# Two adaLN-modulated transformer layers with top-64 indexed and causal attention

A Trainium2 kernel in Tile, and a series of changes to it. Each change is traced through the code, then its result is given.

The kernel runs two transformer layers over 256 tokens: attention, then a gated feed-forward, each scaled, shifted and gated by columns of `modraw`. `load_split` brings each chunk of the projection and feed-forward weights into a `raw` tile and splits it into `hi` and `lo`, and `Group` or `TokenGroup` accumulates three products of the halves in PSUM. The `modraw` columns other than parts 0 and 1 of layer 0 come from queued `ada_tile` and `ada_row_tile` entries, which, after the first three, `tick` releases behind weight loads at `Pace.rate`. `cross` joins one sub-layer to the next: `Tail` sums squares and adds the branch to `x`, `unit` normalises and transposes 256 columns, and the next two groups start on them. Data dependencies order the engines, the `bufs` of each tag limit the tiles in flight, and `issue_after` fixes only the order of instructions on one engine.

## The inputs

The reference program's inputs, by name, type and shape:

~~~text
x: float32 [1, 256, 2048]
c: float32 [1, 2048]
positions: int32 [1, 256]
a_w_in: float32 [1, 2048, 4176]
a_w_o: float32 [1, 2048, 2048]
b_w_in: float32 [1, 2048, 6144]
b_w_o: float32 [1, 2048, 2048]
ada_w: float32 [2, 2048, 12288]
ada_b: float32 [2, 12288]
norm_g: float32 [2, 4, 2048]
ffn_w_in: float32 [2, 2048, 11264]
ffn_w_out: float32 [2, 5632, 2048]
~~~

## The kernel

This version passes the check below.

~~~python
from contextlib import ExitStack
from functools import cached_property
import numpy as np
import concourse.bass as bass
import concourse.tile as tile
from concourse import mybir
F32 = mybir.dt.float32
F32R = mybir.dt.float32r
I32 = mybir.dt.int32
AF = mybir.ActivationFunctionType
ALU = mybir.AluOpType
AX = mybir.AxisListType
D = 2048
S = 256
P = 128
KT = D // P
DEPTH = 2
N_HEADS = 16
HD = 128
ROT = 32
KV = 4
IH = 16
ID = 64
IROT = 16
TOPK = 64
DFF = 5632
FT = DFF // P
CUTS = (0, 8, 15, 22)
EPS = 1e-6
APART = 4
WARM = 10
THETA = 500000.0
QSCALE = float(HD ** -0.5)
ISCALE = float(IH ** -0.5 * ID ** -0.5)
NEG = -3.0e38
RS = 9.0 / 64.0
GONE = -3.4e38
TWO_PI_HI = 6.28125
TWO_PI_MID = float(np.float32(2 * np.pi - 6.28125).view(np.uint32).__and__(np.uint32(0xFFFFE000)).view(np.float32))
TWO_PI_LO = float(np.float32(2 * np.pi - 6.28125 - TWO_PI_MID))
INV_2PI = float(np.float32(1.0 / (2 * np.pi)))
ROUND_MAGIC = 12582912.0
PI_SAFE = 3.1415925
def trunk(ctx, tc, xT, xn, c, c_cols, pos, consts, mod_b, gains, ada, ada_rows, a_small, a_in, a_o, b_in, b_o, f_in, f_out, out):
    nc = tc.nc
    V, A, T, G = nc.vector, nc.scalar, nc.tensor, nc.gpsimd
    one = ctx.enter_context(tc.tile_pool(name="one", bufs=1))
    blk = ctx.enter_context(tc.tile_pool(name="blk", bufs=20))
    wp = ctx.enter_context(tc.tile_pool(name="wp", bufs=4))
    tmp = ctx.enter_context(tc.tile_pool(name="tmp", bufs=4))
    sm = ctx.enter_context(tc.tile_pool(name="sm", bufs=3))
    psum = ctx.enter_context(tc.tile_pool(name="psum", bufs=5, space=bass.MemoryType.PSUM))
    dram = ctx.enter_context(tc.tile_pool(name="dram", bufs=1, space=bass.MemoryType.DRAM))
    psum_a = ctx.enter_context(tc.tile_pool(name="psum_a", bufs=3, space=bass.MemoryType.PSUM))
    def big(dt=F32, shape=(P, 2, 512)):
        return blk.tile(list(shape), dt, tag="blk", name="blk")
    def t2(shape=(P, 2, 256), dt=F32):
        return tmp.tile(list(shape), dt, tag="t2", name="t2")
    def t1(w=S):
        return tmp.tile([P, w], F32, tag="t1", bufs=8, name="t1")
    def soft(shape):
        return tmp.tile(shape, F32, tag="soft", bufs=3, name="soft")
    def bank():
        return psum_a.tile([P, 512], F32, tag="bank", name="bank")
    def acc():
        return psum.tile([P, 512], F32, tag="acc", name="acc")
    c_b = one.tile([P, D], F32, name="c_b")
    c_row = wp.tile([P, D], F32, tag="ada", bufs=2, name="ada")
    nc.sync.dma_start(c_row[0:1, :], c)
    ones_m = one.tile([P, P], F32, name="ones_m")
    V.memset(ones_m, 1.0 / D)
    x_tile = one.tile([P, KT * S], F32, name="x")
    x = x_tile.rearrange("p (k s) -> p k s", k=KT)
    x_tok = x_tile.rearrange("p (t d) -> p t d", t=2)
    for j in range(0, KT, 4):
        nc.sync.dma_start(x[:, j:j + 4, :], xT[:, j:j + 4, :])
    for i in range(4):
        cb = acc()
        T.matmul(cb, ones_m[0:1, :], c_row[0:1, 512 * i:512 * i + 512], start=True, stop=True)
        A.activation(c_b[:, 512 * i:512 * i + 512], cb, AF.Silu, scale=float(D))
    modraw = one.tile([P, DEPTH * 6 * KT], F32, name="modraw")
    modlate = one.tile([P, 2 * KT], F32, name="modlate")
    def small_inputs():
        modb = one.tile([P, DEPTH * 6 * KT], F32, name="modb")
        nc.sync.dma_start(modb, mod_b)
        gain = one.tile([P, DEPTH * 4 * KT], F32, name="gain")
        nc.sync.dma_start(gain, gains)
        cst = one.tile([P, 4], F32, name="cst")
        nc.sync.dma_start(cst, consts)
        c_col = one.tile([P, KT], F32, name="c_col")
        nc.sync.dma_start(c_col, c_cols)
        A.activation(c_col, c_col, AF.Silu)
        return modb, gain, cst, c_col
    jp = t2((P, P))
    G.iota(jp, pattern=[[1, P]], base=0, channel_multiplier=-1, allow_small_or_imprecise_dtypes=True)
    ident = one.tile([P, P], F32, name="ident")
    V.tensor_scalar(ident, jp, 0.0, None, op0=ALU.is_equal)
    scaled_ident = one.tile([P, P], F32, name="scaled_ident")
    V.tensor_scalar(scaled_ident, ident, RS, None, op0=ALU.mult)
    tri1 = one.tile([P, S], F32, name="tri1")
    V.memset(tri1[:, :P], 0.0)
    tri = tri1[:, P:]
    V.tensor_scalar(tri, jp, 0.0, NEG, op0=ALU.is_gt, op1=ALU.mult)
    def rope_tables(col, cos_t, sin_t):
        posi = tmp.tile([P, S], I32, tag="t2", name="posi")
        nc.sync.dma_start(posi, pos.to_broadcast([P, S]))
        ang = t2((P, S))
        V.tensor_copy(ang, posi)
        V.tensor_scalar(ang, ang, cst[:, col:col + 1], None, op0=ALU.mult)
        n = t2((P, S))
        V.tensor_scalar(n, ang, INV_2PI, ROUND_MAGIC, op0=ALU.mult, op1=ALU.add)
        V.tensor_scalar(n, n, ROUND_MAGIC, None, op0=ALU.subtract)
        for part in (TWO_PI_HI, TWO_PI_MID, TWO_PI_LO):
            V.scalar_tensor_tensor(ang, n, -part, ang, op0=ALU.mult, op1=ALU.add)
        V.tensor_scalar(ang, ang, PI_SAFE, -PI_SAFE, op0=ALU.min, op1=ALU.max)
        A.activation(sin_t, ang, AF.Sin)
        A.activation(n, ang, AF.Sin, scale=0.5)
        V.tensor_mul(n, n, n)
        V.tensor_scalar(cos_t, n, -2.0, 1.0, op0=ALU.mult, op1=ALU.add)
        V.tensor_scalar(sin_t, sin_t, cst[:, col + 1:col + 2], None, op0=ALU.mult)
    def mod_col(layer, part, j):
        i = (layer * 6 + part) * KT + j
        return slice(i, i + 1)
    def ada_tile(layer, part, j):
        w = wp.tile([P, D], F32, tag="ada", bufs=2, name="ada")
        nc.sync.dma_start(w, ada[layer, part * KT + j])
        V.scalar_tensor_tensor(w, w, 1.0, c_b, op0=ALU.mult, op1=ALU.mult,
                               accum_out=modraw[:, mod_col(layer, part, j)])
    def ada_halves(part, j):
        for i, sums in enumerate((modraw, modlate)):
            w = big(F32, (P, D // 2))
            nc.sync.dma_start(w, ada[0, part * KT + j, :, i * (D // 2):(i + 1) * (D // 2)])
            V.scalar_tensor_tensor(w, w, 1.0, c_b[:, i * (D // 2):(i + 1) * (D // 2)], op0=ALU.mult, op1=ALU.mult,
                                   accum_out=sums[:, mod_col(0, part, j)])
    row_bank = []
    def ada_row_tile(layer, part, k):
        w = wp.tile([P, D], F32, tag="ada", bufs=2, name="ada")
        nc.sync.dma_start(w, ada_rows[k])
        if k == 0:
            row_bank.append(acc())
        b = row_bank[-1]
        for q in range(4):
            T.matmul(b[32 * q:32 * q + 32, :], c_col[:, k:k + 1].to_broadcast([P, 32]), w[:, 512 * q:512 * q + 512],
                     start=k == 0, stop=k == KT - 1, tile_position=(0, 32 * q))
        if k < KT - 1:
            return
        rows = t2((P, 512))
        A.activation(rows, b, AF.Copy)
        tb = bank()
        for i in range(4):
            T.transpose(tb[:, i * P:(i + 1) * P], rows[:, i * P:(i + 1) * P], ident)
        i = (layer * 6 + part) * KT
        V.tensor_copy(modraw[:, i:i + KT].rearrange("p (q i) -> p q i", q=4),
                      tb.rearrange("p (i q z) -> p q i z", i=4, q=4)[:, :, :, 0])
    class Pace:
        queue = []
        rate = 0.0
        due = 0.0
        ahead = False
        held = False
    def ada_steps(n):
        for _ in range(min(n, len(Pace.queue))):
            fn, *args = Pace.queue.pop(0)
            fn(*args)
    def pace(parts, rate):
        assert not Pace.queue, len(Pace.queue)
        Pace.queue = [(ada_tile, layer_, p, j) for layer_, p in parts for j in range(KT)]
        Pace.rate, Pace.due = rate, 0.0
    def tick(dma):
        Pace.due += Pace.rate
        while Pace.due >= 1.0 and Pace.queue:
            Pace.due -= 1.0
            with tc.issue_after(dma.ins):
                ada_steps(1)
    def cols(t, layer, part, per):
        i = (layer * per + part) * KT
        return t[:, i:i + KT]
    def scale_cols(layer, part, norm):
        out = sm.tile([P, KT], F32, tag="cols", name="cols", bufs=8)
        V.tensor_add(out, cols(modraw, layer, part, 6), cols(modb, layer, part, 6))
        V.scalar_tensor_tensor(out, out, 1.0, cols(gain, layer, norm, 4), op0=ALU.add, op1=ALU.mult)
        return out
    def shift_cols(layer, part):
        out = sm.tile([P, KT], F32, tag="cols", name="cols", bufs=8)
        V.tensor_add(out, cols(modraw, layer, part, 6), cols(modb, layer, part, 6))
        return out
    def gate_cols(layer, part, norm):
        out = sm.tile([P, KT], F32, tag="cols", name="cols", bufs=8)
        V.tensor_add(out, cols(modraw, layer, part, 6), cols(modb, layer, part, 6))
        V.tensor_mul(out, out, cols(gain, layer, norm, 4))
        return out
    def row_of(col):
        b = bank()
        T.transpose(b[:KT, :P], col, ident)
        sb = sm.tile([KT, P], F32, tag="row", name="row", bufs=1)
        A.activation(sb, b[:KT, :P], AF.Copy, scale=RS)
        d = dram.tile([1, D], F32, tag="row", name="row_d", bufs=2)
        nc.sync.dma_start(d.rearrange("o (k p) -> (o k) p", p=P), sb)
        halves = [big(F32, (P, D // 2)) for _ in range(2)]
        for i, half in enumerate(halves):
            nc.sync.dma_start(half, d[:, i * (D // 2):(i + 1) * (D // 2)].to_broadcast([P, D // 2]))
        return [halves[g // 2][:, 512 * (g % 2):512 * (g % 2) + 512] for g in range(4)]
    def split(dst_hi, dst_lo, src):
        return A.activation(dst_hi, src, AF.Copy), V.tensor_sub(dst_lo, src, dst_hi)
    def load_split(src, kk, width, own=None, after=None):
        raw = wp.tile([P, kk, width], F32, tag="raw", bufs=5, name="raw")
        dma = nc.sync.dma_start(raw, src)
        if own == "blk":
            hi, lo = (big(F32R, (P, kk, width)) for _ in range(2))
        elif own == "ada":
            both = wp.tile([P, 2, kk, width], F32R, tag="ada", bufs=2, name="ada")
            hi, lo = both[:, 0], both[:, 1]
        else:
            hi = wp.tile([P, kk, width], F32R, tag="hi", bufs=4, name="hi")
            lo = wp.tile([P, kk, width], F32R, tag="lo", bufs=4, name="lo")
        if after:
            with tc.issue_after(after[0].ins):
                A.activation(hi, raw, AF.Copy)
            with tc.issue_after(after[1].ins):
                V.tensor_sub(lo, raw, hi)
        elif Pace.ahead:
            with tc.high_priority(offset=100):
                split(hi, lo, raw)
        else:
            split(hi, lo, raw)
        if not Pace.held:
            tick(dma)
        return hi, lo
    class Group:
        def __init__(self, srcs, kk, widths, hs, half=False, new=acc, lone=False):
            self.srcs, self.kk, self.widths, self.hs, self.half = srcs, kk, widths, hs, half
            self.lone = lone
            if half and lone:
                self.acc = [new()[:, :S] for _ in widths]
            elif half:
                self.banks = [new() for _ in widths[::2]]
                self.acc = [self.banks[i // 2][:w, (i % 2) * S:(i % 2 + 1) * S] for i, w in enumerate(widths)]
            else:
                self.acc = [new() for _ in widths]
            self.nk = kk * len(srcs)
        def part(self, i, fs, hi, lo):
            def each():
                for f in fs:
                    o = sum(self.widths[:f])
                    for r in range(self.kk):
                        k = i * self.kk + r
                        yield f, self.acc[f], self.widths[f], k, self.hs(k), hi[:, r, o:o + self.widths[f]], lo[:, r, o:o + self.widths[f]]
            def wide(ends):
                for f, a, w, k, h, w_hi, _ in each():
                    if (k == self.nk - 1) == ends:
                        T.matmul(a[:w, :], w_hi, h, start=k == 0, stop=k == self.nk - 1)
            if self.half:
                for f, a, w, k, h, w_hi, w_lo in each():
                    first = k == 0 and (self.lone or f % 2 == 0)
                    T.matmul(a, w_hi, h[:, :S], start=first, stop=False, skip_group_check=True)
                    T.matmul(a, w_hi, h[:, S:], start=False, stop=False, skip_group_check=True)
                for f, a, w, k, h, w_hi, w_lo in each():
                    T.matmul(a, w_lo, h[:, :S], start=False, stop=k == self.nk - 1, skip_group_check=True)
                return
            wide(False)
            for f, a, w, k, h, _, w_lo in each():
                T.matmul(a[:w, S:], w_lo, h[:, :S], start=False, stop=False)
            wide(True)
        def load(self, i, own=None, after=None):
            return load_split(self.srcs[i], self.kk, sum(self.widths), own, after)
        def step(self, i, halves=None):
            hi, lo = halves or self.load(i)
            self.part(i, range(len(self.widths)), hi, lo)
        def run(self, apart=1):
            n = len(self.srcs) - apart
            for i in range(n):
                self.step(i)
            last = [load_split(self.srcs[i], self.kk, sum(self.widths)) for i in range(n, n + apart)]
            for f in range(len(self.widths)):
                for i, (hi, lo) in enumerate(last):
                    self.part(n + i, [f], hi, lo)
            return self
    def evac(dst, g, f, scale=1.0):
        a, w = g.acc[f], g.widths[f]
        if g.half:
            A.activation(dst, a, AF.Copy, scale=scale)
            return
        r = t1()
        A.activation(r[:w], a[:w, S:], AF.Copy, scale=scale)
        if scale == 1.0:
            V.tensor_add(dst, a[:w, :S], r[:w])
        else:
            V.scalar_tensor_tensor(dst, a[:w, :S], scale, r[:w], op0=ALU.mult, op1=ALU.add)
    class TokenGroup:
        def __init__(self, srcs, kk, hs, new=(acc, acc)):
            self.srcs, self.kk, self.hs, self.new = srcs, kk, hs, new
            self.nk = kk * len(srcs)
        @cached_property
        def accs(self):
            return [f() for f in self.new]
        def load(self, i, own=None, after=None):
            return load_split(self.srcs[i], self.kk, 512, own, after)
        def part(self, i, ts, hi, lo):
            for t in ts:
                for r in range(self.kk):
                    k = i * self.kk + r
                    h = self.hs(k)
                    for c in (0, S):
                        T.matmul(self.accs[t], h[:, c + t * P:c + (t + 1) * P], hi[:, r, :],
                                 start=k == 0 and c == 0, stop=False)
            for t in ts:
                for r in range(self.kk):
                    k = i * self.kk + r
                    T.matmul(self.accs[t], self.hs(k)[:, t * P:(t + 1) * P], lo[:, r, :],
                             start=False, stop=k == self.nk - 1)
        def step(self, i, halves=None):
            hi, lo = halves or self.load(i)
            self.part(i, range(2), hi, lo)
        def run(self, apart=0, waiting=()):
            n = len(self.srcs) - apart
            for i in range(n):
                self.step(i)
                while i == 1 and waiting:
                    waiting.pop(0)()
            self.left = [(i, *self.load(i)) for i in range(n, len(self.srcs))]
            return self
        def close(self, t):
            for i, hi, lo in self.left:
                self.part(i, [t], hi, lo)
        def warm(self, other, n):
            i, hi, _ = self.left[-1]
            for r in range(n):
                T.matmul(other.accs[0], self.hs(i * self.kk)[:, :P], hi[:, 0, :], start=True, stop=True)
        def out(self):
            v = big()
            for t in range(2):
                A.activation(v[:, t, :], self.accs[t], AF.Copy)
            return v
    def rsqrt_cols(v, n=2):
        y = sm.tile([P, n], F32, tag="ny", name="ny", bufs=5)
        z = sm.tile([P, n], F32, tag="nu", name="nu")
        m = sm.tile([P, n], F32, tag="nm", name="nm")
        V.tensor_scalar(y.bitcast(I32), v.bitcast(I32), -0.5, 1597463007.0, op0=ALU.mult, op1=ALU.add)
        V.tensor_scalar(m, v, RS, None, op0=ALU.mult)
        for w in (v, m):
            for t in range(n):
                c = slice(t, t + 1)
                V.scalar_tensor_tensor(z[:, c], y[:, c], w[:, c], y[:, c], op0=ALU.mult, op1=ALU.mult)
            V.scalar_tensor_tensor(z, z, -10.0 / 3.0, z, op0=ALU.add, op1=ALU.mult)
            end = V.scalar_tensor_tensor(y, z, 5.0, y, op0=ALU.add, op1=ALU.mult)
        return y, end
    def by_token(y):
        rb = bank()
        for t in range(2):
            T.matmul(rb[:, t * P:(t + 1) * P], y[:, t:t + 1].to_broadcast([P, P]), scaled_ident, start=True, stop=True)
        r = tmp.tile([P, S], F32, tag="r", bufs=1, name="r")
        A.activation(r, rb[:, :S], AF.Copy)
        return r
    def pick(ps, i):
        return ps.rearrange("p (t c) -> p t c", t=4)[:, 2 * i:2 * i + 2, 0]
    def sum_rows(ps, i, sq, start=True, stop=True):
        for t in range(2):
            T.matmul(ps[:, (2 * i + t) * P:(2 * i + t + 1) * P], sq[:, t * P:(t + 1) * P], ones_m,
                     start=start and t == 0, stop=stop and t == 1, skip_group_check=True)
    def bc(r, n):
        return r[:, None, :].to_broadcast([P, n, S])
    def x_norm():
        ps = bank()
        for j in range(0, KT, 2):
            sq = t2()
            A.activation(sq, x[:, j:j + 2, :], AF.Square)
            V.tensor_add(sq[:, 0, :], sq[:, 0, :], sq[:, 1, :])
            sum_rows(ps, 0, sq[:, 0, :], j == 0, j == KT - 2)
        v = sm.tile([P, 2], F32, tag="x2", bufs=1, name="x2")
        V.tensor_scalar(v, pick(ps, 0), EPS, None, op0=ALU.add)
        return by_token(rsqrt_cols(v)[0]), v
    class Tail:
        def __init__(self, g_c, x2=None):
            self.row, self.x2, self.y = row_of(g_c), x2, None
            self.st = sm.tile([P, 6, 4], F32, tag="st", name="st", bufs=2)
            self.r1, self.r2 = [None] * 2, [None] * 2
        def take(self, g, grp, ts=(0, 1), kept=None):
            if self.y is None:
                self.y = kept or [big() for _ in range(4)]
            for t in ts:
                self.one(g, t, grp.accs[t], kept)
            if g == 2:
                n = 2 if self.x2 is None else 6
                self.three = sm.tile([P, 6], F32, tag="three", name="three", bufs=2)
                V.tensor_reduce(self.three[:, :n], self.st[:, :n, 0:3], axis=AX.X, op=ALU.add)
                V.tensor_scalar(self.three[:, 0:2], self.three[:, 0:2], D * EPS, None, op0=ALU.add)
        def one(self, g, t, y, kept):
            out = self.y[g][:, t, :]
            if kept:
                s = t2((P, 512))
                V.tensor_add(s, y, out)
                y = s
            sums = [self.st[:, 2 * i + t, g:g + 1] for i in range(3)]
            A.activation(t2((P, 512)), y, AF.Square, accum_out=sums[0])
            V.tensor_mul(out, y, self.row[g])
            if self.x2 is not None:
                V.scalar_tensor_tensor(t2((P, 512)), out, 1.0, x_tok[:, t, 512 * g:512 * g + 512], op0=ALU.mult,
                                       op1=ALU.mult, accum_out=sums[1])
                A.activation(t2((P, 512)), out, AF.Square, accum_out=sums[2])
        def total(self, i, t, scale):
            v = sm.tile([P, 1], F32, tag="tot%d" % i, name="tot")
            n = 2 * i + t
            V.tensor_scalar(v, self.st[:, n, 3:4], self.three[:, n:n + 1], scale, op0=ALU.add, op1=ALU.mult)
            return v
        def norms(self, t):
            r1, end = rsqrt_cols(self.total(0, t, 1.0 / D), 1)
            self.r1[t] = r1
            if self.x2 is None:
                return end
            xy, gg = self.total(1, t, 2.0 / D), self.total(2, t, 1.0 / D)
            v = sm.tile([P, 1], F32, tag="nv", name="nv")
            V.scalar_tensor_tensor(v, gg, r1, xy, op0=ALU.mult, op1=ALU.add)
            V.scalar_tensor_tensor(v, v, r1, self.x2[:, t:t + 1], op0=ALU.mult, op1=ALU.add)
            V.tensor_scalar(v, v, EPS, None, op0=ALU.max)
            self.r2[t], end = rsqrt_cols(v, 1)
            return end
        def add_to_x(self, t, f, w):
            xs = x_tok[:, t, f:f + w]
            y = self.y[f // 512][:, t, f % 512:f % 512 + w]
            V.scalar_tensor_tensor(xs, y, self.r1[t], xs, op0=ALU.mult, op1=ALU.add)
            return xs
        def finish(self, grp, kept):
            n = 2
            grp.close(0)
            self.take(3, grp, [0], kept)
            end = self.norms(0)
            grp.close(1)
            sums = [acc() for _ in range(n)]
            for g in range(n):
                T.matmul(sums[g], ident, x_tok[:, 1, 512 * g:512 * g + 512], start=True, stop=False)
            with tc.issue_after(end.ins):
                self.take(3, grp, [1], kept)
                self.norms(1)
            for t in range(2):
                if t:
                    diag = t1()[:, :P]
                    V.tensor_scalar(diag, ident, self.r1[1], None, op0=ALU.mult)
                for g in range(4):
                    xs = x_tok[:, t, 512 * g:512 * g + 512]
                    if t and g < n:
                        T.matmul(sums[g], diag, self.y[g][:, t, :], start=False, stop=True)
                        A.activation(xs, sums[g], AF.Copy)
                    else:
                        self.add_to_x(t, 512 * g, 512)
                    nc.sync.dma_start(out[t * P:(t + 1) * P, 512 * g:512 * g + 512], xs)
    def ahead(groups):
        h = []
        gs = groups(lambda k: h[k // 2][:, k % 2, :])
        Pace.held = True
        return h, gs, [[g.load(jj, own=own) for g in gs] for jj, own in enumerate(("ada", "blk"))]
    def cross(tail, last, kept, first, a_c, s_c, squares):
        h, gs, halves = first
        a_r = sm.tile([P, KT], F32, tag="cols", name="cols", bufs=8)
        V.tensor_scalar(a_r, a_c, RS, None, op0=ALU.mult)
        scaled = {}
        def unit(jj, t):
            w = 256 if jj < 2 else 512
            if w == 256 or jj % 2 == 0:
                xs = tail.add_to_x(t, 256 * jj, w)
                scaled[t] = t1() if w == 256 else t2((P, 512))
                A.activation(scaled[t], xs, AF.Copy, scale=tail.r2[t])
            b = bank()
            for i in range(2):
                c = P * i + (256 * jj) % w
                T.transpose(b[:, i * P:(i + 1) * P], scaled[t][:, c:c + P], ident)
            if t == 0:
                h.append(big(F32R))
            f = t1().rearrange("p (i s) -> p i s", i=2)
            c, d = (slice(2 * jj + i, 2 * jj + i + 1) for i in range(2))
            V.tensor_scalar(f[:, 0, :], b[:, :P], a_r[:, c], s_c[:, c], op0=ALU.mult, op1=ALU.add)
            A.activation(f[:, 1, :], b[:, P:2 * P], AF.Identity, scale=a_r[:, d], bias=s_c[:, d])
            return split(h[jj][:, :, t * P:(t + 1) * P], h[jj][:, :, S + t * P:S + (t + 1) * P], f)
        def parts(jj, t):
            for g, hl in zip(gs, halves[jj]):
                g.part(jj, [t], *hl)
        last.close(0)
        tail.take(3, last, [0], kept)
        end = tail.norms(0)
        unit(0, 0)
        last.close(1)
        last.warm(gs[0], WARM)
        with tc.issue_after(end.ins):
            tail.take(3, last, [1], kept)
        before = unit(1, 0)
        parts(0, 0)
        parts(1, 0)
        end = tail.norms(1)
        after = unit(0, 1)
        with tc.issue_after(end.ins):
            before = [before, unit(1, 1)]
        parts(0, 1)
        parts(1, 1)
        for jj in range(2, KT // 2):
            Pace.held = jj == 2
            halves.append([g.load(jj, after=after if jj == 2 else None) for g in gs])
            for t in range(2):
                with tc.issue_after(before[t][1].ins), tc.issue_after(end.ins):
                    before[t] = unit(jj, t)
            for t in range(2):
                parts(jj, t)
        x2 = None
        if squares:
            sx = sm.tile([P, 2, 4], F32, tag="sx", name="sx", bufs=1)
            for t in range(2):
                for g in range(4):
                    A.activation(t2((P, 512)), x_tok[:, t, 512 * g:512 * g + 512], AF.Square, accum_out=sx[:, t, g:g + 1])
            x2 = sm.tile([P, 2], F32, tag="x2", bufs=1, name="x2")
            V.tensor_reduce(x2, sx, axis=AX.X, op=ALU.add)
            V.tensor_scalar(x2, x2, 1.0 / D, EPS, op0=ALU.mult, op1=ALU.add)
        return h, gs, x2
    SWAP16 = [(i + 16) % 32 for i in range(32)]
    SWAP8 = [(i + 8) % 16 if i < 16 else i for i in range(32)]
    def rope_heads(t):
        q, s, u = t1(), t1(), t1()
        for j in range(4):
            A.activation(q[ROT * j:ROT * (j + 1), :], t[0:ROT, j, :], AF.Copy)
        V.stream_shuffle(out=s, in_=q, mask=SWAP16)
        V.tensor_mul(s, s, sin_q)
        V.tensor_mul(u, q, cos_q)
        V.tensor_add(u, u, s)
        for j in range(4):
            A.activation(t[0:ROT, j, :], u[ROT * j:ROT * (j + 1), :], AF.Copy)
    def rope_index(t, m):
        s = t2()[:, :m, :]
        V.stream_shuffle(out=s, in_=t, mask=SWAP8)
        V.tensor_mul(s, s, bc(sin_i, m))
        u = t2()[:, :m, :]
        V.tensor_mul(u, t, bc(cos_i, m))
        V.tensor_add(t, u, s)
    def attend(q, v, heads, o_tiles, mask0, mask1):
        o_tiles += [big(F32R) for _ in range(2)]
        first = bank()
        for n, (qi, kt, vc, h) in enumerate(heads):
            T.matmul(first[:, n * P:(n + 1) * P], q[:, qi, 0:P], kt[:, 0:P], start=True, stop=True)
        second = []
        for half in range(2):
            b = bank()
            for n in range(2):
                qi, kt, vc, h = heads[2 * half + n]
                T.matmul(b[:, n * S:(n + 1) * S], q[:, qi, P:2 * P], kt, start=True, stop=True)
            second.append(b)
        def softmax(ps, m, width, mask):
            p = soft([P, m, width])
            mx = sm.tile([P, m], F32, tag="mx", name="mx")
            rs = sm.tile([P, m], F32, tag="rs", name="rs")
            for i in range(m):
                V.tensor_tensor_reduce(p[:, i, :], ps[:, i * width:(i + 1) * width], mask, 1.0, NEG, ALU.add, ALU.max,
                                       mx[:, i:i + 1])
            V.tensor_scalar(mx, mx, -1.0, None, op0=ALU.mult)
            for i in range(m):
                A.activation(p[:, i, :], p[:, i, :], AF.Exp, bias=mx[:, i:i + 1], accum_out=rs[:, i:i + 1])
            V.reciprocal(rs, rs)
            for i in range(m):
                A.activation(p[:, i, :], p[:, i, :], AF.Copy, scale=rs[:, i:i + 1])
            return p
        p0 = softmax(first, 4, P, mask0)
        for half in range(2):
            p1 = softmax(second[half], 2, S, mask1)
            for n in range(2):
                qi, kt, vc, h = heads[2 * half + n]
                pt = bank()
                T.transpose(pt[:, 0:P], p0[:, 2 * half + n, :], ident)
                T.transpose(pt[:, P:2 * P], p1[:, n, 0:P], ident)
                T.transpose(pt[:, 2 * P:3 * P], p1[:, n, P:2 * P], ident)
                ps = tmp.tile([P, 3 * P], F32, tag="pT", bufs=2, name="pT")
                A.activation(ps, pt[:, :3 * P], AF.Copy)
                o = bank()
                T.matmul(o[:, 0:S], v[:, 0, vc], ps[:, 0:S], start=True, stop=False)
                T.matmul(o[:, P:S], v[:, 1, vc], ps[:, S:S + P], start=False, stop=True)
                dst = o_tiles[h // 2]
                split(dst[:, h % 2, :S], dst[:, h % 2, S:], o[:, :S])
    def ffn_groups(layer, which):
        return lambda hs: [TokenGroup([f_in[layer, n, i] for i in range(KT // 2)], 2, hs) for n in which]
    def activate(grp, act):
        uts = []
        for t in range(2):
            gt, ut = t1(), t1()
            A.activation(gt, grp.accs[t][:, 256:], AF.Silu)
            V.tensor_mul(ut, grp.accs[t][:, :256], gt)
            uts.append(ut)
        def turn():
            b = bank()
            for t in range(2):
                for i in range(2):
                    T.transpose(b[:, i * S + t * P:i * S + (t + 1) * P], uts[t][:, i * P:(i + 1) * P], ident)
            split(act[:, :, :S], act[:, :, S:], b.rearrange("p (i s) -> p i s", i=2))
        return turn
    def ffn(layer, h, first, tail, groups=None):
        hs = lambda k: h[k // 2][:, k % 2, :]
        ready = list(first)
        parts = list(zip(CUTS, CUTS[1:]))
        kept = []
        for n, (start, end) in enumerate(parts):
            acts, waiting = [], []
            for i in range(start, end):
                grp = ready.pop(0) if ready else ffn_groups(layer, [i])(hs)[0].run(waiting=waiting)
                acts.append(big(F32R))
                waiting.append(activate(grp, acts[-1]))
            ends = n == len(parts) - 1
            if ends:
                tail = tail()
            for g in range(4):
                if ends and g == 3 and groups:
                    then = ahead(groups)
                grp = TokenGroup([f_out[layer, g, i] for i in range(start, end)], 2,
                                 lambda k: acts[k // 2][:, k % 2, :]).run(APART if ends and g == 3 else 0, waiting)
                if ends and g < 3:
                    tail.take(g, grp, kept=kept)
                elif not ends:
                    if n == 0:
                        kept.append(big())
                    for t in range(2):
                        if n == 0:
                            A.activation(kept[g][:, t, :], grp.accs[t], AF.Copy)
                        else:
                            V.tensor_add(kept[g][:, t, :], grp.accs[t], kept[g][:, t, :])
        return tail, grp, kept, groups and then
    def ada_in(jj):
        for j in (2 * jj, 2 * jj + 1):
            for p in (1, 0):
                ada_halves(p, j)
    ada_in(0)
    modb, gain, cst, c_col = small_inputs()
    r, x2 = x_norm()
    cos_q = one.tile([P, S], F32, name="cos_q")
    sin_q = one.tile([P, S], F32, name="sin_q")
    h = []
    hs = lambda k: h[k // 2][:, k % 2, :]
    grp_i = [Group([a_in[n, i] for i in range(8)], 2, [P] * 4, hs, half=True) for n in range(2)]
    grp_k = Group([a_in[2, i] for i in range(8)], 2, [P] * 4, hs, half=True, new=bank)
    grp_v = TokenGroup([a_in[3, i] for i in range(8)], 2, hs, (acc, bank))
    qi_t = [big(F32, (P, 4, S)) for _ in range(2)]
    for jj in range(KT // 2):
        if jj == 2:
            rope_tables(0, cos_q, sin_q)
        if jj == 5:
            index = big(F32, (P, 4, S))
            cos_i, sin_i = index[:, 0, :], index[:, 1, :]
            rope_tables(2, cos_i, sin_i)
        if jj < KT // 2 - 1:
            ada_in(jj + 1)
        j = 2 * jj
        a_c = sm.tile([P, 2], F32, tag="ac", name="ac")
        s_c = sm.tile([P, 2], F32, tag="sc", name="sc")
        cs = slice(KT + j, KT + j + 2)
        V.tensor_add(a_c, modraw[:, cs], modb[:, cs])
        V.tensor_add(s_c, modraw[:, j:j + 2], modb[:, j:j + 2])
        V.tensor_add(a_c, a_c, modlate[:, cs])
        V.tensor_add(s_c, s_c, modlate[:, j:j + 2])
        V.scalar_tensor_tensor(a_c, a_c, 1.0, gain[:, j:j + 2], op0=ALU.add, op1=ALU.mult)
        ht = big(F32R)
        f = t2()
        V.tensor_mul(f, x[:, j:j + 2, :], bc(r, 2))
        for i in range(2):
            A.activation(f[:, i, :], f[:, i, :], AF.Identity, scale=a_c[:, i:i + 1], bias=s_c[:, i:i + 1])
        split(ht[:, :, :S], ht[:, :, S:], f)
        h.append(ht)
        for g in grp_i:
            g.step(jj)
        grp_k.step(jj)
        grp_v.step(jj)
    for i in range(4):
        evac(qi_t[0][:, i, :], grp_i[0], i)
    grp_s = Group([a_small[i] for i in range(2)], 8, [ID + IH], hs, half=True)
    for i in range(2):
        grp_s.step(i)
    Pace.ahead = True
    pace([(0, 4), (0, 3)], 0.75)
    rows = [(ada_row_tile, 0, 2, k) for k in range(KT)]
    Pace.queue = [t for i in range(4) for t in Pace.queue[2 * i:2 * i + 2] + rows[4 * i:4 * i + 4]] + Pace.queue[8:]
    Pace.due = 5.0
    ada_steps(3)
    ki_t = t2()[:, 0:1, :]
    sw = t1()
    evac(sw[0:ID + IH], grp_s, 0)
    nc.sync.dma_start(ki_t[0:ID, 0, :], sw[0:ID])
    nc.sync.dma_start(ki_t[ID:2 * ID, 0, :], sw[0:ID])
    rope_index(ki_t, 1)
    wi_ps = bank()
    for t in range(2):
        T.transpose(wi_ps[:, t * IH:(t + 1) * IH], sw[ID:ID + IH, t * P:(t + 1) * P], ident[ID:ID + IH, ID:ID + IH])
    wi = sm.tile([P, 2 * IH], F32, tag="wi", bufs=1, name="wi")
    A.activation(wi, wi_ps[:, :2 * IH], AF.Copy, scale=ISCALE)
    for n in range(2):
        for i in range(4):
            if n:
                evac(qi_t[n][:, i, :], grp_i[n], i)
        for i in (0, 2):
            rope_index(qi_t[n][:, i:i + 2, :], 2)
    k_t = big(F32, (P, 4, S))
    for i in range(4):
        evac(k_t[:, i, :], grp_k, i)
    v_t = grp_v.out()
    masks = []
    for t in range(2):
        width = (t + 1) * P
        isc = index[:, 2 + t, :width]
        for quad in range(IH // 4):
            for i in range(2):
                b = bank()
                for n in range(2):
                    pair = 2 * quad + n
                    T.matmul(b[:, n * width:(n + 1) * width],
                             qi_t[pair // 4][i * ID:(i + 1) * ID, pair % 4, t * P:(t + 1) * P],
                             ki_t[i * ID:(i + 1) * ID, 0, :width], start=True, stop=True)
                rl = t2((P, 2, width))
                A.activation(rl, b[:, :2 * width].rearrange("p (m w) -> p m w", m=2), AF.Relu)
                for n in range(2):
                    col = t * IH + 2 * (2 * quad + n) + i
                    if quad == 0 and i == 0 and n == 0:
                        V.tensor_scalar(isc, rl[:, 0, :], wi[:, col:col + 1], None, op0=ALU.mult)
                    else:
                        V.scalar_tensor_tensor(isc, rl[:, n, :], wi[:, col:col + 1], isc, op0=ALU.mult, op1=ALU.add)
        V.tensor_add(isc[:, t * P:], isc[:, t * P:], tri)
        for _ in range(TOPK // 8):
            m8 = sm.tile([P, 8], F32, tag="m8", name="m8")
            V.max(out=m8, in_=isc)
            V.match_replace(out=isc, in_to_replace=m8, in_values=isc, imm_value=GONE)
        V.tensor_scalar(isc, isc, -3.35e38, NEG, op0=ALU.is_gt, op1=ALU.mult)
        V.tensor_tensor(isc[:, t * P:], isc[:, t * P:], tri, op=ALU.min)
        masks.append(isc)
    for t in range(2):
        nc.sync.dma_start(x_tok[:, t, :], xn[t * P:(t + 1) * P, :])
    rope_heads(k_t)
    o_t = []
    for hg in range(4):
        q_t = big(F32, (P, 4, S))
        g = Group([a_in[4 + hg, i] for i in range(8)], 2, [P] * 4, hs, half=True).run()
        for i in range(4):
            evac(q_t[:, i, :], g, i, QSCALE)
        rope_heads(q_t)
        attend(q_t, v_t,
               [(i, k_t[:, hg, :], slice(hg * HD, (hg + 1) * HD), 4 * hg + i) for i in range(4)],
               o_t, *masks)
    def out_proj(w, o_t, tail, groups):
        for g in range(4):
            if g == 3:
                first = ahead(groups)
            grp = TokenGroup([w[g, i] for i in range(8)], 2, lambda k: o_t[k // 2][:, k % 2, :]).run(APART if g == 3 else 0)
            if g < 3:
                tail.take(g, grp)
        return tail, grp, None, first
    Pace.ahead = False
    Pace.rate = 0.7
    end = out_proj(a_o, o_t, Tail(gate_cols(0, 2, 1), x2), ffn_groups(0, (0, 1)))
    h, first, x2 = cross(*end, scale_cols(0, 4, 2), shift_cols(0, 3), True)
    pace([(0, 5), (1, 1), (1, 0), (1, 2)], 0.36)
    def v_groups(which):
        return lambda hs: [TokenGroup([b_in[8 + n, i] for i in range(8)], 2, hs) for n in which]
    end = ffn(0, h, first, lambda: Tail(gate_cols(0, 5, 3), x2), v_groups((0, 1)))
    def b_group(n, hs, new=acc):
        return Group([b_in[n, i] for i in range(8)], 2, [P] * 4, hs, new=new)
    h, first, x2 = cross(*end, scale_cols(1, 1, 0), shift_cols(1, 0), True)
    hs = lambda k: h[k // 2][:, k % 2, :]
    pace([(1, 4), (1, 3)], 0.5)
    o_t = []
    v_ready = [g.out() for g in first]
    for hg in range(4):
        k_t = big(F32, (P, 4, S))
        q_t = big(F32, (P, 4, S))
        g = b_group(4 + hg, hs).run()
        for i in range(4):
            evac(k_t[:, i, :], g, i)
        rope_heads(k_t)
        g = b_group(hg, hs).run()
        for i in range(4):
            evac(q_t[:, i, :], g, i, QSCALE)
        rope_heads(q_t)
        v_t = v_ready.pop(0) if v_ready else v_groups([hg])(hs)[0].run().out()
        attend(q_t, v_t,
               [(i, k_t[:, i, :], slice(i * HD, (i + 1) * HD), 4 * hg + i) for i in range(4)],
               o_t, tri, tri1)
    end = out_proj(b_o, o_t, Tail(gate_cols(1, 2, 1), x2), ffn_groups(1, (0, 1)))
    h, first, _ = cross(*end, scale_cols(1, 4, 2), shift_cols(1, 3), False)
    pace([(1, 5)], 0.12)
    tail, last, kept, _ = ffn(1, h, first, lambda: Tail(gate_cols(1, 5, 3)))
    tail.finish(last, kept)
def _chunks(w, kk=2):
    k, n = w.shape
    return np.ascontiguousarray(w.reshape(k // (P * kk), kk, P, n // 512, 512).transpose(3, 0, 2, 1, 4))
def _columns(v):
    return np.ascontiguousarray(v.reshape(-1, P).T)
def _constants():
    out = np.zeros((P, 4), np.float32)
    def fill(col, base, half):
        f = np.float32(THETA) ** (-np.arange(half, dtype=np.float32) / np.float32(half))
        out[base:base + half, col] = f
        out[base + half:base + 2 * half, col] = f
        out[base:base + half, col + 1] = -1.0
        out[base + half:base + 2 * half, col + 1] = 1.0
    for n in range(P // ROT):
        fill(0, ROT * n, ROT // 2)
    fill(2, 0, IROT // 2)
    fill(2, ID, IROT // 2)
    return out
def kernel(x, c, positions, a_w_in, a_w_o, b_w_in, b_w_o, ada_w, ada_b, norm_g, ffn_w_in, ffn_w_out):
    import concourse.bacc as bacc
    from concourse.bass_utils import run_bass_kernel_spmd
    x, c, positions, a_w_in, a_w_o, b_w_in, b_w_o, ada_w, ada_b, norm_g, ffn_w_in, ffn_w_out = (
        np.asarray(v) for v in
        (x, c, positions, a_w_in, a_w_o, b_w_in, b_w_o, ada_w, ada_b, norm_g, ffn_w_in, ffn_w_out))
    aw = a_w_in[0]
    n_q, n_kv, n_qi = N_HEADS * HD, KV * HD, IH * ID
    q0, k0, v0, i0 = 0, n_q, n_q + n_kv, n_q + 2 * n_kv
    ki0 = i0 + n_qi
    a_in = _chunks(np.concatenate([aw[:, i0:ki0], aw[:, k0:v0], aw[:, v0:i0], aw[:, q0:k0]], axis=1))
    a_small = np.ascontiguousarray(aw[:, ki0:ki0 + ID + IH].reshape(2, 8, P, ID + IH).transpose(0, 2, 1, 3))
    f_in = []
    for l in range(DEPTH):
        u = ffn_w_in[l][:, :DFF].reshape(D, DFF // 256, 1, 256)
        g = ffn_w_in[l][:, DFF:].reshape(D, DFF // 256, 1, 256)
        f_in.append(_chunks(np.concatenate([u, g], axis=2).reshape(D, 2 * DFF)))
    f_out = [_chunks(ffn_w_out[l]) for l in range(DEPTH)]
    arrays = {
        "xT": np.ascontiguousarray(x[0].T.reshape(KT, P, S).transpose(1, 0, 2)),
        "xn": np.ascontiguousarray(x[0]),
        "c": np.ascontiguousarray(c),
        "c_cols": _columns(c),
        "pos": np.ascontiguousarray(positions),
        "consts": _constants(),
        "mod_b": _columns(ada_b),
        "gains": _columns(norm_g),
        "ada": np.ascontiguousarray(ada_w.transpose(0, 2, 1)).reshape(DEPTH, 6 * KT, P, D),
        "ada_rows": np.ascontiguousarray(ada_w[0].reshape(KT, P, 6, D)[:, :, 2, :]),
        "a_small": a_small,
        "a_in": a_in,
        "a_o": _chunks(a_w_o[0]),
        "b_in": _chunks(b_w_in[0]),
        "b_o": _chunks(b_w_o[0]),
        "f_in": np.stack(f_in),
        "f_out": np.stack(f_out),
    }
    nc = bacc.Bacc("TRN2", target_bir_lowering=False, num_devices=1)
    args = [nc.dram_tensor(n, a.shape, mybir.dt.from_np(a.dtype), kind="ExternalInput").ap() for n, a in arrays.items()]
    out = nc.dram_tensor("out", (S, D), F32, kind="ExternalOutput").ap()
    with tile.TileContext(nc) as tc, ExitStack() as ctx:
        trunk(ctx, tc, *args, out)
    r = run_bass_kernel_spmd(nc, [arrays], core_ids=[0])
    return np.asarray(r.results[0]["out"])[None]
~~~

## The check

Each version is built for the chip and then run in the instruction-level simulator with its race detector on. The run must end, and the outputs must be finite and agree with the reference within bounds. A version can fail by a data race (a PSUM bank conflict among them), a semaphore race, a deadlock, NaN or inf, wrong values, a read of memory that it has not written, or a refusal by the build. The simulator fills memory that was never written with NaN and refuses most reads of bytes that still belong to an earlier tile. Tile gives a tile its slot at its first write; tiles of one tag take their slots in the order in which the code first writes them, while other ready work may be reordered; a deadlock over slots is found when the kernel is built.

## Change 1, to the kernel above

~~~diff
--- before.py
+++ after.py
@@ -157,7 +157,6 @@
         rate = 0.0
         due = 0.0
         ahead = False
-        held = False
     def ada_steps(n):
         for _ in range(min(n, len(Pace.queue))):
             fn, *args = Pace.queue.pop(0)
@@ -223,7 +222,7 @@
                 split(hi, lo, raw)
         else:
             split(hi, lo, raw)
-        if not Pace.held:
+        if not own and not after:
             tick(dma)
         return hi, lo
     class Group:
@@ -446,7 +445,6 @@
     def ahead(groups):
         h = []
         gs = groups(lambda k: h[k // 2][:, k % 2, :])
-        Pace.held = True
         return h, gs, [[g.load(jj, own=own) for g in gs] for jj, own in enumerate(("ada", "blk"))]
     def cross(tail, last, kept, first, a_c, s_c, squares):
         h, gs, halves = first
@@ -491,10 +489,9 @@
         parts(0, 1)
         parts(1, 1)
         for jj in range(2, KT // 2):
-            Pace.held = jj == 2
             halves.append([g.load(jj, after=after if jj == 2 else None) for g in gs])
             for t in range(2):
-                with tc.issue_after(before[t][1].ins), tc.issue_after(end.ins):
+                with tc.issue_after(before[t][1].ins):
                     before[t] = unit(jj, t)
             for t in range(2):
                 parts(jj, t)
@@ -741,7 +738,7 @@
                 tail.take(g, grp)
         return tail, grp, None, first
     Pace.ahead = False
-    Pace.rate = 0.7
+    Pace.rate = 0.5
     end = out_proj(a_o, o_t, Tail(gate_cols(0, 2, 1), x2), ffn_groups(0, (0, 1)))
     h, first, x2 = cross(*end, scale_cols(0, 4, 2), shift_cols(0, 3), True)
     pace([(0, 5), (1, 1), (1, 0), (1, 2)], 0.36)
~~~

The change removes `Pace.held` so that `load_split` ticks unless `own` or `after` is given, drops the `end` edge around the later `unit` calls, and lowers `Pace.rate` to 0.5. Two things are to be checked: whether every `ada_tile` whose `modraw` columns `shift_cols` reads can get an `ada` slot beside the tiles of `ahead`, and whether the later `unit` calls stay ordered after what they read.

The queue starts with 48 entries and `ada_steps(3)` leaves 45. The 32 query loads at 0.75, added to `Pace.due = 5.0`, pop 29, so 16 stay: part 3 of layer 0, j = 0 to 15. In `out_proj` the 24 loads of g = 0 to 2 at 0.5 pop 12. At g = 3 `ahead` comes first. Its `own` loads do not tick, and its two `both` tiles take both `ada` slots. The eight loads that follow pop j = 12 to 15, whose tiles find no slot.

A `both` tile is released after `parts(0, 0)` and `parts(0, 1)`. These read `h[0]`, which `unit` computes with `s_c`, the result of `shift_cols(0, 3)`. That call reads all 16 columns, four of them written by the waiting tiles. The circle is closed. `raw` fills behind it: the jj = 2 splits follow `after`, jj = 3 waits behind them for `hi`, and jj = 4 takes the fifth slot.

The later `unit` calls keep their data dependencies, so the dropped edge plays no part.

Verdict: it deadlocks.

Result: the version deadlocked.

~~~text
DeadlockException: Deadlock detected!
Tile ada_3866 (needed by I-3867, InstDMACopy from kernel.py::126) is waiting for a slot of tag 'ada' (without tag= or offset=, a tile's tag is its name) of pool 'wp' (bufs=2); all of that tag's slots are held by ada_3820, ada_3825.
Tile raw_4309 (needed by I-4310, InstDMACopy from kernel.py::206) is waiting for a slot of tag 'raw' (without tag= or offset=, a tile's tag is its name) of pool 'wp' (bufs=5); all of that tag's slots are held by raw_4191, raw_4197, raw_4250, raw_4256, raw_4303.
If the tiles on a line above must be live at the same time, raise bufs= for their tag or give some of them another tag.
  line 833, in kernel: with tile.TileContext(nc) as tc, ExitStack() as ctx:
~~~

## Change 2, to the kernel above

~~~diff
--- before.py
+++ after.py
@@ -306,8 +306,9 @@
             for t in ts:
                 for r in range(self.kk):
                     k = i * self.kk + r
-                    T.matmul(self.accs[t], self.hs(k)[:, t * P:(t + 1) * P], lo[:, r, :],
-                             start=False, stop=k == self.nk - 1)
+                    end = T.matmul(self.accs[t], self.hs(k)[:, t * P:(t + 1) * P], lo[:, r, :],
+                                   start=False, stop=k == self.nk - 1)
+            return end
         def step(self, i, halves=None):
             hi, lo = halves or self.load(i)
             self.part(i, range(2), hi, lo)
@@ -452,57 +453,84 @@
         h, gs, halves = first
         a_r = sm.tile([P, KT], F32, tag="cols", name="cols", bufs=8)
         V.tensor_scalar(a_r, a_c, RS, None, op0=ALU.mult)
-        scaled = {}
-        def unit(jj, t):
+        scaled = {0: [], 1: []}
+        def behind(*ins):
+            stack = ExitStack()
+            for i in ins:
+                stack.enter_context(tc.issue_after(i.ins))
+            return stack
+        def scale(jj, t):
             w = 256 if jj < 2 else 512
-            if w == 256 or jj % 2 == 0:
-                xs = tail.add_to_x(t, 256 * jj, w)
-                scaled[t] = t1() if w == 256 else t2((P, 512))
-                A.activation(scaled[t], xs, AF.Copy, scale=tail.r2[t])
+            xs = tail.add_to_x(t, 256 * jj, w)
+            scaled[t] = scaled[t][-1:] + [(256 * jj, t1() if w == 256 else t2((P, 512)))]
+            A.activation(scaled[t][-1][1], xs, AF.Copy, scale=tail.r2[t])
+        def turn(jj, t):
+            f0, xs = [v for v in scaled[t] if v[0] <= 256 * jj][-1]
             b = bank()
             for i in range(2):
-                c = P * i + (256 * jj) % w
-                T.transpose(b[:, i * P:(i + 1) * P], scaled[t][:, c:c + P], ident)
+                c = 256 * jj - f0 + P * i
+                pe = T.transpose(b[:, i * P:(i + 1) * P], xs[:, c:c + P], ident)
             if t == 0:
                 h.append(big(F32R))
             f = t1().rearrange("p (i s) -> p i s", i=2)
             c, d = (slice(2 * jj + i, 2 * jj + i + 1) for i in range(2))
             V.tensor_scalar(f[:, 0, :], b[:, :P], a_r[:, c], s_c[:, c], op0=ALU.mult, op1=ALU.add)
             A.activation(f[:, 1, :], b[:, P:2 * P], AF.Identity, scale=a_r[:, d], bias=s_c[:, d])
-            return split(h[jj][:, :, t * P:(t + 1) * P], h[jj][:, :, S + t * P:S + (t + 1) * P], f)
+            return pe, *split(h[jj][:, :, t * P:(t + 1) * P], h[jj][:, :, S + t * P:S + (t + 1) * P], f)
+        def part(n, jj, t):
+            return gs[n].part(jj, [t], *halves[jj][n])
         def parts(jj, t):
-            for g, hl in zip(gs, halves[jj]):
-                g.part(jj, [t], *hl)
+            part(0, jj, t)
+            return part(1, jj, t)
         last.close(0)
         tail.take(3, last, [0], kept)
         end = tail.norms(0)
-        unit(0, 0)
+        scale(0, 0)
+        _, act, dve = turn(0, 0)
         last.close(1)
         last.warm(gs[0], WARM)
-        with tc.issue_after(end.ins):
+        with behind(end):
             tail.take(3, last, [1], kept)
-        before = unit(1, 0)
+        with behind(act, dve):
+            scale(1, 0)
+        turn(1, 0)
         parts(0, 0)
-        parts(1, 0)
+        pe = part(0, 1, 0)
         end = tail.norms(1)
-        after = unit(0, 1)
-        with tc.issue_after(end.ins):
-            before = [before, unit(1, 1)]
-        parts(0, 1)
-        parts(1, 1)
-        for jj in range(2, KT // 2):
-            Pace.held = jj == 2
-            halves.append([g.load(jj, after=after if jj == 2 else None) for g in gs])
-            for t in range(2):
-                with tc.issue_after(before[t][1].ins), tc.issue_after(end.ins):
-                    before[t] = unit(jj, t)
-            for t in range(2):
-                parts(jj, t)
+        scale(0, 1)
+        with behind(pe):
+            pe, act, dve = turn(0, 1)
+        with behind(pe):
+            pe = part(1, 1, 0)
+        with behind(act, dve):
+            scale(1, 1)
+            scale(2, 0)
+        with behind(pe):
+            _, act, dve = turn(1, 1)
+        with behind(act, dve):
+            scale(2, 1)
+        halves.append([g.load(2, after=(act, dve)) for g in gs])
+        for jj in range(KT // 2):
+            Pace.held = jj < 2
+            if jj > 0:
+                pe = parts(jj, 0) if jj > 1 else parts(0, 1)
+            if 0 < jj < KT // 2 - 1:
+                if jj > 1:
+                    halves.append([g.load(jj + 1, after=(act, dve)) for g in gs])
+                with behind(pe):
+                    for t in range(2):
+                        _, act, dve = turn(jj + 1, t)
+                if jj % 2 == 0 and jj < KT // 2 - 2:
+                    with behind(act, dve):
+                        for t in range(2):
+                            scale(jj + 2, t)
+            if jj:
+                parts(jj, 1)
         x2 = None
         if squares:
             sx = sm.tile([P, 2, 4], F32, tag="sx", name="sx", bufs=1)
-            for t in range(2):
-                for g in range(4):
+            for t, g in ((t, g) for t in range(2) for g in range(4)):
+                with behind(act):
                     A.activation(t2((P, 512)), x_tok[:, t, 512 * g:512 * g + 512], AF.Square, accum_out=sx[:, t, g:g + 1])
             x2 = sm.tile([P, 2], F32, tag="x2", bufs=1, name="x2")
             V.tensor_reduce(x2, sx, axis=AX.X, op=ALU.add)
@@ -665,7 +693,7 @@
     for i in range(2):
         grp_s.step(i)
     Pace.ahead = True
-    pace([(0, 4), (0, 3)], 0.75)
+    pace([(0, 4), (0, 3)], 0.9)
     rows = [(ada_row_tile, 0, 2, k) for k in range(KT)]
     Pace.queue = [t for i in range(4) for t in Pace.queue[2 * i:2 * i + 2] + rows[4 * i:4 * i + 4]] + Pace.queue[8:]
     Pace.due = 5.0
@@ -741,7 +769,7 @@
                 tail.take(g, grp)
         return tail, grp, None, first
     Pace.ahead = False
-    Pace.rate = 0.7
+    Pace.rate = 0.5
     end = out_proj(a_o, o_t, Tail(gate_cols(0, 2, 1), x2), ffn_groups(0, (0, 1)))
     h, first, x2 = cross(*end, scale_cols(0, 4, 2), shift_cols(0, 3), True)
     pace([(0, 5), (1, 1), (1, 0), (1, 2)], 0.36)
~~~

The change splits `unit` in `cross` into `scale` and `turn`, interleaves them with the matmul parts under `behind` edges, and alters two pacing rates. Two things are to be checked: whether each `turn` reads a `scaled` tile that covers its columns and is still held, and whether the `behind` edges, together with the `t1`, `t2`, `bank`, `hi` and `lo` slots, leave an order without a cycle.

`scaled[t]` keeps two entries, and `turn` takes the newest that starts at or below `256 * jj`. The tiles start at 0 and 256 (256 wide), then 512, 1024 and 1536 (512 wide). So `turn(3, t)`, `turn(5, t)` and `turn(7, t)` read columns 256 to 511 of their tile, and every other `turn` reads from column 0. `scale(4, t)` is traced after `turn(3, t)`, and `scale(6, t)` after `turn(5, t)`, so two of the four `t2` slots are live. Every read is covered.

Each `behind` names instructions traced before its block, so every edge points back in the code. `load(jj + 1)` stands before `parts(jj, 1)`, which makes four `hi` and four `lo` tiles live, exactly `bufs=4`; `last.close(1)` and `last.warm`, both earlier in the code, have released those of `last.left`. A `turn` needs one of three `bank` slots and, with its scaled tile, at most two of eight `t1`. Code order is always possible.

Pacing pops 33 at 5 + 32 × 0.9 = 33.8, then the last 12 at 0.8 + 24 × 0.5 = 12.8, before `ahead`.

Verdict: it passes the check.

Result: the version passed the check.

## Change 3, to the kernel above

~~~diff
--- before.py
+++ after.py
@@ -157,7 +157,6 @@
         rate = 0.0
         due = 0.0
         ahead = False
-        held = False
     def ada_steps(n):
         for _ in range(min(n, len(Pace.queue))):
             fn, *args = Pace.queue.pop(0)
@@ -223,7 +222,7 @@
                 split(hi, lo, raw)
         else:
             split(hi, lo, raw)
-        if not Pace.held:
+        if not own and not after:
             tick(dma)
         return hi, lo
     class Group:
@@ -446,7 +445,6 @@
     def ahead(groups):
         h = []
         gs = groups(lambda k: h[k // 2][:, k % 2, :])
-        Pace.held = True
         return h, gs, [[g.load(jj, own=own) for g in gs] for jj, own in enumerate(("ada", "blk"))]
     def cross(tail, last, kept, first, a_c, s_c, squares):
         h, gs, halves = first
@@ -491,10 +489,9 @@
         parts(0, 1)
         parts(1, 1)
         for jj in range(2, KT // 2):
-            Pace.held = jj == 2
             halves.append([g.load(jj, after=after if jj == 2 else None) for g in gs])
             for t in range(2):
-                with tc.issue_after(before[t][1].ins), tc.issue_after(end.ins):
+                with tc.issue_after(before[t][1].ins):
                     before[t] = unit(jj, t)
             for t in range(2):
                 parts(jj, t)
~~~

The change replaces the `Pace.held` flag with a test of `own` and `after` in `load_split`, and drops the `end` edge around the later `unit` calls in `cross`. Two things are to be checked: whether `Pace.queue` is empty by the time the tiles of `ahead` hold both `ada` slots, and whether the later `unit` calls still follow the writes and slot releases they need.

With `Pace.due = 5.0` and 45 entries left after `ada_steps(3)`, the 32 query loads at 0.75 bring `due` to 29, so 29 are popped and 16 stay. The 24 loads of g = 0 to 2 in `out_proj` add 24 × 0.7 = 16.8, and the sixteenth entry goes at the twenty-third load. `ahead` runs after these, so both `ada` slots go to its tiles with the queue empty, and the g = 3 loads that now tick find nothing to pop. Before the second `ahead`, 64 entries need 178 of 241 loads; before the third, 32 need 64 of 104.

A later `unit` with even jj reads `tail.r1[t]` and `tail.r2[t]`, written by `norms(t)`, and its own columns of `x_tok`, which no other `unit` touches; one with odd jj reads the `scaled[t]` of the even one before it. These reads are tracked dependencies on earlier code.

Its slots come free in code order: two scaled tiles of four `t2`, one `f` of eight `t1`, one `b` of three `bank`, and two `hi` and two `lo` of four, read by `parts(jj, t)` before the next load. No wait points forward.

Verdict: it passes the check.

Result: the version passed the check.

## Change 4, on top of change 3

~~~diff
--- before.py
+++ after.py
@@ -1,5 +1,4 @@
 from contextlib import ExitStack
-from functools import cached_property
 import numpy as np
 import concourse.bass as bass
 import concourse.tile as tile
@@ -287,11 +286,9 @@
             V.scalar_tensor_tensor(dst, a[:w, :S], scale, r[:w], op0=ALU.mult, op1=ALU.add)
     class TokenGroup:
         def __init__(self, srcs, kk, hs, new=(acc, acc)):
-            self.srcs, self.kk, self.hs, self.new = srcs, kk, hs, new
+            self.srcs, self.kk, self.hs = srcs, kk, hs
+            self.accs = [f() for f in new]
             self.nk = kk * len(srcs)
-        @cached_property
-        def accs(self):
-            return [f() for f in self.new]
         def load(self, i, own=None, after=None):
             return load_split(self.srcs[i], self.kk, 512, own, after)
         def part(self, i, ts, hi, lo):
@@ -375,7 +372,9 @@
             self.r1, self.r2 = [None] * 2, [None] * 2
         def take(self, g, grp, ts=(0, 1), kept=None):
             if self.y is None:
-                self.y = kept or [big() for _ in range(4)]
+                self.y = kept or []
+            if len(self.y) == g:
+                self.y.append(big())
             for t in ts:
                 self.one(g, t, grp.accs[t], kept)
             if g == 2:
@@ -442,12 +441,10 @@
                     else:
                         self.add_to_x(t, 512 * g, 512)
                     nc.sync.dma_start(out[t * P:(t + 1) * P, 512 * g:512 * g + 512], xs)
-    def ahead(groups):
+    def cross(tail, last, kept, a_c, s_c, groups, squares):
         h = []
         gs = groups(lambda k: h[k // 2][:, k % 2, :])
-        return h, gs, [[g.load(jj, own=own) for g in gs] for jj, own in enumerate(("ada", "blk"))]
-    def cross(tail, last, kept, first, a_c, s_c, squares):
-        h, gs, halves = first
+        halves = [[g.load(jj, own=own) for g in gs] for jj, own in enumerate(("ada", "blk"))]
         a_r = sm.tile([P, KT], F32, tag="cols", name="cols", bufs=8)
         V.tensor_scalar(a_r, a_c, RS, None, op0=ALU.mult)
         scaled = {}
@@ -479,20 +476,20 @@
         last.warm(gs[0], WARM)
         with tc.issue_after(end.ins):
             tail.take(3, last, [1], kept)
-        before = unit(1, 0)
+        unit(1, 0)
         parts(0, 0)
         parts(1, 0)
         end = tail.norms(1)
         after = unit(0, 1)
         with tc.issue_after(end.ins):
-            before = [before, unit(1, 1)]
+            unit(1, 1)
         parts(0, 1)
         parts(1, 1)
         for jj in range(2, KT // 2):
             halves.append([g.load(jj, after=after if jj == 2 else None) for g in gs])
-            for t in range(2):
-                with tc.issue_after(before[t][1].ins):
-                    before[t] = unit(jj, t)
+            with tc.issue_after(end.ins):
+                for t in range(2):
+                    unit(jj, t)
             for t in range(2):
                 parts(jj, t)
         x2 = None
@@ -582,7 +579,7 @@
                     T.transpose(b[:, i * S + t * P:i * S + (t + 1) * P], uts[t][:, i * P:(i + 1) * P], ident)
             split(act[:, :, :S], act[:, :, S:], b.rearrange("p (i s) -> p i s", i=2))
         return turn
-    def ffn(layer, h, first, tail, groups=None):
+    def ffn(layer, h, first, tail):
         hs = lambda k: h[k // 2][:, k % 2, :]
         ready = list(first)
         parts = list(zip(CUTS, CUTS[1:]))
@@ -597,8 +594,6 @@
             if ends:
                 tail = tail()
             for g in range(4):
-                if ends and g == 3 and groups:
-                    then = ahead(groups)
                 grp = TokenGroup([f_out[layer, g, i] for i in range(start, end)], 2,
                                  lambda k: acts[k // 2][:, k % 2, :]).run(APART if ends and g == 3 else 0, waiting)
                 if ends and g < 3:
@@ -611,7 +606,7 @@
                             A.activation(kept[g][:, t, :], grp.accs[t], AF.Copy)
                         else:
                             V.tensor_add(kept[g][:, t, :], grp.accs[t], kept[g][:, t, :])
-        return tail, grp, kept, groups and then
+        return tail, grp, kept
     def ada_in(jj):
         for j in (2 * jj, 2 * jj + 1):
             for p in (1, 0):
@@ -729,25 +724,23 @@
         attend(q_t, v_t,
                [(i, k_t[:, hg, :], slice(hg * HD, (hg + 1) * HD), 4 * hg + i) for i in range(4)],
                o_t, *masks)
-    def out_proj(w, o_t, tail, groups):
+    def out_proj(w, o_t, tail):
         for g in range(4):
-            if g == 3:
-                first = ahead(groups)
             grp = TokenGroup([w[g, i] for i in range(8)], 2, lambda k: o_t[k // 2][:, k % 2, :]).run(APART if g == 3 else 0)
             if g < 3:
                 tail.take(g, grp)
-        return tail, grp, None, first
+        return tail, grp, None
     Pace.ahead = False
-    Pace.rate = 0.7
-    end = out_proj(a_o, o_t, Tail(gate_cols(0, 2, 1), x2), ffn_groups(0, (0, 1)))
-    h, first, x2 = cross(*end, scale_cols(0, 4, 2), shift_cols(0, 3), True)
+    Pace.rate = 0.5
+    end = out_proj(a_o, o_t, Tail(gate_cols(0, 2, 1), x2))
+    h, first, x2 = cross(*end, scale_cols(0, 4, 2), shift_cols(0, 3), ffn_groups(0, (0, 1)), True)
     pace([(0, 5), (1, 1), (1, 0), (1, 2)], 0.36)
+    end = ffn(0, h, first, lambda: Tail(gate_cols(0, 5, 3), x2))
+    def b_group(n, hs, new=acc):
+        return Group([b_in[n, i] for i in range(8)], 2, [P] * 4, hs, new=new)
     def v_groups(which):
         return lambda hs: [TokenGroup([b_in[8 + n, i] for i in range(8)], 2, hs) for n in which]
-    end = ffn(0, h, first, lambda: Tail(gate_cols(0, 5, 3), x2), v_groups((0, 1)))
-    def b_group(n, hs, new=acc):
-        return Group([b_in[n, i] for i in range(8)], 2, [P] * 4, hs, new=new)
-    h, first, x2 = cross(*end, scale_cols(1, 1, 0), shift_cols(1, 0), True)
+    h, first, x2 = cross(*end, scale_cols(1, 1, 0), shift_cols(1, 0), v_groups((0, 1)), True)
     hs = lambda k: h[k // 2][:, k % 2, :]
     pace([(1, 4), (1, 3)], 0.5)
     o_t = []
@@ -767,10 +760,10 @@
         attend(q_t, v_t,
                [(i, k_t[:, i, :], slice(i * HD, (i + 1) * HD), 4 * hg + i) for i in range(4)],
                o_t, tri, tri1)
-    end = out_proj(b_o, o_t, Tail(gate_cols(1, 2, 1), x2), ffn_groups(1, (0, 1)))
-    h, first, _ = cross(*end, scale_cols(1, 4, 2), shift_cols(1, 3), False)
+    end = out_proj(b_o, o_t, Tail(gate_cols(1, 2, 1), x2))
+    h, first, _ = cross(*end, scale_cols(1, 4, 2), shift_cols(1, 3), ffn_groups(1, (0, 1)), False)
     pace([(1, 5)], 0.12)
-    tail, last, kept, _ = ffn(1, h, first, lambda: Tail(gate_cols(1, 5, 3)))
+    tail, last, kept = ffn(1, h, first, lambda: Tail(gate_cols(1, 5, 3)))
     tail.finish(last, kept)
 def _chunks(w, kk=2):
     k, n = w.shape
~~~

The change moves the early loads from `ahead` into `cross`, creates `accs` eagerly, grows `Tail.y` one tile at a time, reorders `unit` behind `end`, and sets `Pace.rate` to 0.5. Two things are to be checked: whether `take` finds the right `self.y[g]` for both tokens, with and without `kept`, and whether `Pace.queue` is drained before `shift_cols` reads `modraw` and `cross` fills the `ada` slots.

Without `kept`, `take` starts from an empty list, and `len(self.y) == g` holds on the first call for each g from 0 to 3, so tile g lands at index g. `take(3, last, [1], kept)` finds four tiles and appends none, so token 1 uses the tile of token 0. With `kept`, the list already has four, and no g up to 3 equals that length. `out_proj` and `ffn` return three values, matching the first three parameters of `cross`.

Sixteen entries and `due` = 0 remain when `Pace.rate = 0.5` is set. No `own` load stands inside `out_proj` now, so its 32 loads all tick: 32 × 0.5 = 16. The last entry goes at the last load, before `shift_cols(0, 3)` is evaluated and before `cross` writes its two `ada` tiles. Later queues drain within 178 of 248 and 64 of 112 loads.

The eager `accs` take slots only at their first write. The `end` edges point back in the code, and `norms` keeps four `ny` tiles in five slots.

Verdict: it passes the check.

Result: the version passed the check.
